# A change to a kernel

A Trainium2 kernel in Tile. Each change is traced through the code before it is run; then its result is given, and at the end why.

## The inputs

From the reference program:

~~~python
D_MODEL = 1024
BATCH = 1
SEQ = 512
DEPTH = 2
N_MEM = 256
BLOCK_Q = 128
MIX_WIDTH = D_MODEL
MEM_WIDTH = D_MODEL // 4
MAIN_WIDTH = MIX_WIDTH - MEM_WIDTH
MEM_HEADS = 4
MEM_DIM = MEM_WIDTH // MEM_HEADS
MLA_V = 64
MLA_HEADS = MAIN_WIDTH // MLA_V
MLA_NOPE = 64
MLA_ROPE = 32
MLA_QK = MLA_NOPE + MLA_ROPE
Q_LORA = 384
KV_LORA = 256
ROPE_THETA = 10000.0
MAX_POS_OFFSET = 4096
FOX_DIM = 64
FOX_HEADS = MAIN_WIDTH // FOX_DIM
EPS = 1e-6
N_A = (DEPTH + 1) // 2
N_B = DEPTH // 2
A_IN = Q_LORA + KV_LORA + MLA_ROPE + MEM_WIDTH + MIX_WIDTH
B_IN = 3 * MAIN_WIDTH + FOX_HEADS + MEM_WIDTH + MIX_WIDTH
DEPTH_2 = 1
CHUNK = 64
SSD_HEADS = 16
SSD_HEAD_DIM = 64
SSD_INNER = SSD_HEADS * SSD_HEAD_DIM
SSD_GROUPS = 2
SSD_STATE = 128
SSD_CONV = 4
SSD_SCAN_CHUNK = CHUNK
CONV_DIM = SSD_INNER + 2 * SSD_GROUPS * SSD_STATE
SB_HEADS = 16
SB_HEAD_DIM = 64
SB_INNER = SB_HEADS * SB_HEAD_DIM
SB_BLOCK = 128
N_BRANCH = 2
IN_COLS = sum(IN_SIZES)
_drawn_inputs = setup_inputs
def setup_inputs(seed=0):
    out = dict(first_inputs(seed))
    for name, value in second_inputs(seed + 1).items():
        if name != "x":
            out[name + "_2"] = value
    return out
def setup_inputs(seed=0):
    import zlib
    import numpy as np
    out = dict(_drawn_inputs(seed))
    spreads = {}
    factors = {'norm_post': 4.422,
     'mem_norm': 7.424,
     'q_norm_a': 6.038,
     'kv_norm_a': 3.917,
     'b_gate_2': 46.847,
     'conv_b_2': 17.932,
     'd_skip_2': 139.691,
     'norm_pre_2': 4.692,
     'dt_bias_2': 2.819,
     'a_log_2': 3.979,
     'ssd_norm_2': 23.935,
     'norm_post_2': 7.132}
    for name, (base, spread) in spreads.items():
        noise = np.random.default_rng([zlib.crc32(name.encode()), seed]).standard_normal(out[name].shape)
        drawn = base * np.exp(spread * noise) if base else spread * noise
        out[name] = __import__('jax').numpy.asarray(drawn.astype(out[name].dtype))
    for name, factor in factors.items():
        out[name] = (out[name] * factor).astype(out[name].dtype)
    return out
~~~

## The kernel

This version passes the check below. Parts that the changes do not touch are left out, as marked.

~~~python
from contextlib import ExitStack
import numpy as np
import concourse.bass as bass
import concourse.tile as tile
from concourse import mybir
from concourse._compat import with_exitstack
F32 = mybir.dt.float32
F32R = mybir.dt.float32r
I32 = mybir.dt.int32
AF = mybir.ActivationFunctionType
ALU = mybir.AluOpType
AX = mybir.AxisListType
S = 512
D = 1024
M = 256
KT = 8
P = 128
EPS = 1e-6
BIG = float(2.0 ** 100)
OFF = {0: 0, 1: 512, 3: 896, 2: 1024}
BANKS = ((0, 512), (512, 512), (1024, 256))
NPK = 1280
SV = {}
# ... lines 24 to 31 left out
NSV = _n
CT = {}
# ... lines 34 to 40 left out
NCT = _n
@with_exitstack
def tile_kernel(ctx: ExitStack, tc: tile.TileContext, I, out, tap=None):
    nc = tc.nc
    V, A, G, T, SY = nc.vector, nc.scalar, nc.gpsimd, nc.tensor, nc.sync
    cp = ctx.enter_context(tc.tile_pool(name="cp", bufs=1))
    wp = ctx.enter_context(tc.tile_pool(name="wp", bufs=3))
    pg = ctx.enter_context(tc.tile_pool(name="pg", bufs=55))
    wk = ctx.enter_context(tc.tile_pool(name="wk", bufs=2))
    sm = ctx.enter_context(tc.tile_pool(name="sm", bufs=4))
    ps = ctx.enter_context(tc.tile_pool(name="ps", bufs=2, space=bass.MemoryType.PSUM))
    uid = [0]
    def nm(s):
        uid[0] += 1
        return f"{s}{uid[0]}"
    def page(dt=F32):
        return pg.tile([P, S], dt, tag="page", name=nm("page"))
    def tmp(dt=F32):
        return wk.tile([P, S], dt, tag="tmp", name=nm("tmp"), bufs=6)
    def bank(tag, bufs):
        return ps.tile([P, 512], F32, tag=tag, name=nm(tag), bufs=bufs)
    def pj():
        return bank("pj", 2)
    def at():
        return bank("at", 5)
    def pvb():
        return bank("pv", 1)
    def small(n=4, dt=F32):
        return sm.tile([P, n], dt, tag=f"small{n}", name=nm("sm"), bufs=12)
    def mm(o, l, r, start, stop, skip=False):
        if skip:
            T.matmul(o, l, r, start=start, stop=stop, skip_group_check=True)
        else:
            T.matmul(o, l, r, start=start, stop=stop)
    def tt(o, a, b, op, eng=None):
        (eng or V).tensor_tensor(o, a, b, op=op)
    def stt(o, a, s, b, op0, op1):
        V.scalar_tensor_tensor(o, a, s, b, op0=op0, op1=op1)
    def hi(o, a, scale=1.0):
        A.activation(o, a, AF.Copy, scale=scale)
    def lo(o, a, h, scale=None, eng=None):
        if scale is None:
            tt(o, a, h.bitcast(F32), ALU.subtract, eng)
        else:
            stt(o, a, scale, h.bitcast(F32), ALU.mult, ALU.subtract)
    ct = cp.tile([P, NCT], F32, name="ct")
    sv = cp.tile([P, NSV], F32, name="sv")
    def svc(name, k=0):
        c = SV[name] + k
        return sv[:, c:c + 1]
    def c_(name, w):
        c = CT[name]
        return ct[:, c:c + w]
    def load_h(src):
        ts_ = [page() for _ in range(KT)]
        for k in range(KT):
            SY.dma_start(ts_[k], src[:, k * S:(k + 1) * S])
        return ts_
    hT = load_h(I["x"])
    SY.dma_start(sv, I["sv"])
    SY.dma_start(ct, I["ct"])
    pos_i = wk.tile([P, S], I32, tag="tmp", name="pos_i", bufs=6)
    SY.dma_start(pos_i, I["pos"])
    memT = [page() for _ in range(4)]
    for k in range(4):
        SY.dma_start(memT[k], I["mem"][:, k * S:(k + 1) * S])
    ident = c_("ident", P)
    cmask = c_("cmask", S)
    ones = cp.tile([P, P], F32, name="ones")
    G.memset(ones, 1.0)
    zeros = cp.tile([P, 64], F32, name="zeros")
    G.memset(zeros, 0.0)
    identR = cp.tile([P, P], F32R, name="identR")
    A.activation(identR, ident, AF.Copy)
    sbmaskR = cp.tile([P, P], F32R, name="sbmaskR")
    A.activation(sbmaskR, c_("sbmask", P), AF.Copy)
    negtriR = cp.tile([P, P], F32R, name="negtriR")
    A.activation(negtriR, c_("negtri", P), AF.Copy)
    negoneR = cp.tile([P, P], F32R, name="negoneR")
    A.activation(negoneR, ones, AF.Copy, scale=-1.0)
    VZ = []
    for i in range(3):
        pair = []
        for w in range(2):
            t = cp.tile([P, 4, 192], F32R, name=f"vz{i}_{w}")
# ... lines 126 to 129 left out
    def vz_next():
        v = VZ[vzi[0] % 3]
        vzi[0] += 1
        return v
    def vz_out(t, j0, nj):
        return t.rearrange("p j (a b) -> p j a b", b=64)[:, j0:j0 + nj, 0:3:2, :]
    wcount = [0]
    def wunit(src, n=1024):
        raw = wp.tile([P, 1024], F32, tag="wr", name=nm("wr"), bufs=3)
        h = wp.tile([P, 1024], F32R, tag="wh", name=nm("wh"), bufs=2)
        l = wp.tile([P, 1024], F32R, tag="wl", name=nm("wl"), bufs=2)
        SY.dma_start(raw[:, :n], src)
        hi(h[:, :n], raw[:, :n])
        wcount[0] += 1
        lo(l[:, :n], raw[:, :n], h[:, :n], eng=G if wcount[0] % 3 else V)
        return h, l
    def fm(po, w, X, nk=KT, base=0, stride=P, m=P, n=S):
        h, l = w
        XH, XL = X
        for k in range(nk):
            mm(po[:m, :n], h[:, base + k * stride: base + k * stride + m], XH[k][:, :n], k == 0, False)
        for k in range(nk):
            mm(po[:m, :n], l[:, base + k * stride: base + k * stride + m], XH[k][:, :n], False, False)
        for k in range(nk):
            mm(po[:m, :n], h[:, base + k * stride: base + k * stride + m], XL[k][:, :n], False, k == nk - 1)
    def proj(src, X, n=S):
        po = pj()
        fm(po, wunit(src), X, n=n)
        return po
    def rnorm(ss, n, ntok):
        nb = ntok // P
        po = pj()
        for j in range(nb):
            mm(po[:, j:j + 1], ss[:, j * P:(j + 1) * P], ones[:, 0:1], True, True)
        v = small(4)[:, :nb]
        V.tensor_scalar(v, po[:, :nb], 1.0 / n, EPS, op0=ALU.mult, op1=ALU.add)
        yi = small(4, I32)[:, :nb]
        V.tensor_scalar(yi, v.bitcast(I32), 1, None, op0=ALU.logical_shift_right)
        y = small(4, I32)[:, :nb]
        V.tensor_scalar(y, yi, -1.0, 1597463007.0, op0=ALU.mult, op1=ALU.add)
        y = y.bitcast(F32)
        for _ in range(3):
            a = small(4)[:, :nb]
            tt(a, y, y, ALU.mult)
            b = small(4)[:, :nb]
            stt(b, a, -0.5, v, ALU.mult, ALU.mult)
            y2 = small(4)[:, :nb]
            stt(y2, b, 1.5, y, ALU.add, ALU.mult)
            y = y2
        return y
    def bcast(r, ntok):
        nb = ntok // P
        d = tmp()
        d3 = d.rearrange("p (j q) -> p j q", q=P)[:, :nb]
        tt(d3, ident.unsqueeze(1).to_broadcast([P, nb, P]), r.unsqueeze(2).to_broadcast([P, nb, P]), ALU.mult)
        po = pj()
        mm(po[:, :ntok], ones, d[:, :ntok], True, True)
        return po
    def sumsq(tiles, ntok=S, src_psum=None):
        ss = None
        for t in tiles:
            q = tmp()
            A.activation(q[:, :ntok], t, AF.Square)
            if ss is None:
                ss = q
            else:
                tt(ss[:, :ntok], ss[:, :ntok], q[:, :ntok], ALU.add)
        return ss
    def normed(tiles, rb, gname, ntok=S):
        XH, XL = [], []
        for k, t in enumerate(tiles):
            f = tmp()[:, :ntok]
            stt(f, t, svc(gname, k), rb[:, :ntok], ALU.mult, ALU.mult)
            h, l = page(F32R), page(F32R)
            hi(h[:, :ntok], f)
            lo(l[:, :ntok], f, h[:, :ntok], eng=G if k % 2 else V)
            XH.append(h)
            XL.append(l)
        return XH, XL
    def q_stack(po, scale=1.0):
        t = wk.tile([P, 2, S], F32R, tag="qs", name=nm("qs"), bufs=2)
        hi(t[0:64, 0], po[0:64], scale)
        hi(t[64:128, 1], po[64:128], scale)
        stt(t[64:128, 0], po[0:64], scale, t[0:64, 0].bitcast(F32), ALU.mult, ALU.subtract)
        stt(t[0:64, 1], po[64:128], scale, t[64:128, 1].bitcast(F32), ALU.mult, ALU.subtract)
        return t
    def k_dup(po, n=S, scale=None):
        hl = wk.tile([P, 2, S], F32R, tag="hl", name=nm("hl"), bufs=1)
        t = wk.tile([P, 2, 2, S], F32R, tag="kd", name=nm("kd"), bufs=2)
        hi(hl[:, 0, :n], po[:, :n], scale or 1.0)
        lo(hl[:, 1, :n], po[:, :n], hl[:, 0, :n], scale=scale)
        for a in range(2):
            for b in range(2):
                SY.dma_start(t[64 * b:64 * b + 64, a, :, :n].bitcast(F32), hl[64 * a:64 * a + 64, :, :n].bitcast(F32))
        return t
    def v_tm(srcs, X, nj, ncol_half=4):
        ws = [wunit(s) for s in srcs]
        XH, XL = X
        slots = [vz_next(), vz_next()]
        for j0 in range(0, nj, 2):
            po = pj()
            for j in (j0, j0 + 1):
                o = po[:, (j - j0) * 256:(j - j0) * 256 + 256]
                tk = slice(j * P, (j + 1) * P)
                for ps_, (x, wi) in enumerate(((XH, 0), (XH, 1), (XL, 0))):
                    for k in range(KT):
                        w = ws[k // 4][wi][:, (k % 4) * 256:(k % 4) * 256 + 256]
                        mm(o, x[k][:, tk], w, ps_ == 0 and k == 0, ps_ == 2 and k == KT - 1)
            p4 = po.rearrange("p (j a b) -> p j a b", j=2, b=64)
            for p2 in range(2):
                zh, zl = slots[p2]
                src = p4[:, :, 2 * p2:2 * p2 + 2, :]
                hi(vz_out(zh, j0, 2), src)
                lo(vz_out(zl, j0, 2), src, vz_out(zh, j0, 2))
        return slots
    def softmax_T(scores, scale, causal):
        mx, nb, l, rl = small(4), small(4), small(4), small(4)
        if causal:
            p3, p02, p1 = page(), page(), page()
            pt = (p02[:, 0:128], p1[:, 0:256], p02[:, 128:512], p3)
        else:
            p01, p23 = page(), page()
            pt = (p01[:, :M], p01[:, M:], p23[:, :M], p23[:, M:])
        sb = None
        for i in (3, 2, 1, 0) if causal else range(4):
            n = (i + 1) * P if causal else M
            if causal:
                if i != 0:
                    sb = at()
                if i == 2:
                    s2 = sb
                sp = (s2[:, 384:512] if i == 0 else sb[:, :n])
            else:
                if i % 2 == 0:
                    sb = at()
                sp = sb[:, (i % 2) * M:(i % 2) * M + M]
            scores(i, sp, n)
            p = pt[i]
            if causal:
                V.tensor_tensor_reduce(p, sp, cmask[:, S - n:], op0=ALU.add, op1=ALU.max,
                                       accum_out=mx[:, i:i + 1], scale=1.0, scalar=-3.0e38)
                src = p
            else:
                V.tensor_reduce(mx[:, i:i + 1], sp, axis=AX.X, op=ALU.max)
                src = sp
            V.tensor_scalar(nb[:, i:i + 1], mx[:, i:i + 1], -scale, None, op0=ALU.mult)
            A.activation(p, src, AF.Exp, bias=nb[:, i:i + 1], scale=scale, accum_out=l[:, i:i + 1])
            V.reciprocal(rl[:, i:i + 1], l[:, i:i + 1])
            V.tensor_scalar(p, p, rl[:, i:i + 1], None, op0=ALU.mult)
        PH, PL = [], []
        if causal:
            groups = (((2,), 2, 256), ((1, 3), 1, 512), ((0,), 0, 512))
        else:
            groups = (((0,), 0, 512), ((1,), 1, 512))
        for js, bi, w in groups:
            tb = at()
            for j in js:
                for i in range(j if causal else 0, 4):
                    c = OFF[j] + (i - j) * P - bi * 512 if causal else i * P
                    T.transpose(tb[:, c:c + P], pt[i][:, j * P:(j + 1) * P], ident)
            h, l2 = page(F32R), page(F32R)
            hi(h[:, :w], tb[:, :w])
            lo(l2[:, :w], tb[:, :w], h[:, :w])
            PH.append(h)
            PL.append(l2)
        if causal:
            PH.reverse()
            PL.reverse()
        return PH, PL
    def pv_acc(pv, vz, a, PH, PL, causal, first, last):
        zh, zl = vz
        js = range(4) if causal else range(2)
        seq = []
        for j in js:
            if causal:
                bi, c, w, q0 = OFF[j] // 512, OFF[j] % 512, S - j * P, j * P
            else:
                bi, c, w, q0 = j, 0, S, 0
            vs = slice(64 * a, 64 * a + P)
            for z, p in ((zh, PH), (zl, PH), (zh, PL)):
                seq.append((pv[:, q0:q0 + w], z[:, j, vs], p[bi][:, c:c + w]))
        for n, (o, l, r) in enumerate(seq):
            mm(o, l, r, first and n == 0, last and n == len(seq) - 1)
    def gated(pv, sg2):
        f = tmp()
        stt(f, pv, 0.5, sg2, ALU.mult, ALU.mult)
        h, l = page(F32R), page(F32R)
        hi(h, f)
        lo(l, f, h, eng=G)
        return h, l
    def silu2(po, o=None):
        t = tmp()
        A.activation(t, po, AF.Tanh, scale=0.5)
        o = o or page()
        stt(o, t, 1.0, po, ALU.add, ALU.mult)
        return o
    pos_f = tmp()
    V.tensor_copy(pos_f, pos_i)
    rope = []
    for w in ("a", "b"):
# ... lines 330 to 332 left out
        V.tensor_scalar(kk, u, 12582912.0, None, op0=ALU.add)
        V.tensor_scalar(kk, kk, 12582912.0, None, op0=ALU.subtract)
# ... lines 335 to 341 left out
        if w == "a":
            G.memset(r[0:64], 1.0)
        else:
            G.memset(r[64:128], 1.0)
        rope.append(r)
    mem_t = [memT[k // 2][:, (k % 2) * M:(k % 2) * M + M] for k in range(KT)]
    ss = sumsq(mem_t, M)
    rb = bcast(rnorm(ss, D, M), M)
    mn = [page(F32R) for _ in range(8)]
    MX = tuple([mn[4 * w + k // 2][:, (k % 2) * M:(k % 2) * M + M] for k in range(KT)] for w in range(2))
    for k in range(KT):
        f = tmp()[:, :M]
        stt(f, mem_t[k], svc("memn", k), rb[:, :M], ALU.mult, ALU.mult)
        hi(MX[0][k], f)
        lo(MX[1][k], f, MX[0][k])
    hsave = [tc.dram_tile([P, KT * S], F32, name=f"hsave{i}") for i in range(2)]
    def residual(X, wsrc, gname, src, dst):
        os, ss = [], None
        hT = load_h(src)
        for n in range(KT):
            po = proj(wsrc[n], X)
            o = page()
            A.activation(o, po, AF.Copy)
            q = tmp()
            A.activation(q, po, AF.Square)
            if ss is None:
                ss = q
            else:
                tt(ss, ss, q, ALU.add)
            os.append(o)
        rb = bcast(rnorm(ss, D, S), S)
        for k in range(KT):
            stt(os[k], os[k], svc(gname, k), rb, ALU.mult, ALU.mult)
            tt(os[k], hT[k], os[k], ALU.add)
            SY.dma_start(dst[:, k * S:(k + 1) * S], os[k])
        return os
    def prenorm(hT, gname):
        ss = sumsq(hT)
        rb = bcast(rnorm(ss, D, S), S)
        return normed(hT, rb, gname)
    def mem_attention(layer, qsrc, X, Y, sg):
        km = []
        for p2 in range(2):
            po = proj(I["wm"][layer * 4 + p2], MX, n=M)
            km.append(k_dup(po, M))
        vm = v_tm([I["wm"][layer * 4 + 2], I["wm"][layer * 4 + 3]], MX, 2)
        for p2 in range(2):
            qs = q_stack(proj(qsrc[p2], X))
            pv = pvb()
            for a in range(2):
                def scores(i, sp, n):
                    mm(sp, qs[:, a, i * P:(i + 1) * P], km[p2][:, a, 0, :M], True, False)
                    mm(sp, qs[:, a, i * P:(i + 1) * P], km[p2][:, a, 1, :M], False, True)
                PH, PL = softmax_T(scores, 0.125, False)
                pv_acc(pv, vm[p2], a, PH, PL, False, a == 0, a == 1)
            Y[6 + p2] = gated(pv, sg[6 + p2])
    X = prenorm(hT, "pre0")
    if tap:
        for k in range(KT):
            tap(f"xa{k}", X[0][k].bitcast(F32))
    cq = []
    for n in range(3):
        o = page()
        A.activation(o, proj(I["wa"][n], X), AF.Copy)
        cq.append(o)
    ckv = []
    for n in range(2):
        o = page()
        A.activation(o, proj(I["wa"][3 + n], X), AF.Copy)
        ckv.append(o)
    po = pj()
    fm(po, wunit(I["wkr"], 512), X, stride=64, m=64)
    kr = tmp()
    tt(kr[0:64], po[0:64], rope[1][0:64], ALU.mult)
    po = pj()
    mm(po, c_("fold", P)[0:64], kr[0:64], True, True)
    krh = [page(F32R), page(F32R)]
    hi(krh[0], po)
    lo(krh[1], po, krh[0])
    def k_slots():
        kt = [wk.tile([P, 2, 2, S], F32R, tag="kd", name=f"ks{i}", bufs=2) for i in range(2)]
        return [kt[i // 2][:, i % 2] for i in range(4)]
    sg = [silu2(proj(I["wa"][7 + n], X)) for n in range(8)]
    Y = [None] * 8
    mem_attention(0, [I["wa"][5], I["wa"][6]], X, Y, sg)
    KS = k_slots()
    for i in range(4):
        r = slice(64, 128) if i % 2 == 0 else slice(0, 64)
        for w in range(2):
            SY.dma_start(KS[i][r, w].bitcast(F32), krh[w][r].bitcast(F32))
    cqn = normed(cq, bcast(rnorm(sumsq(cq), 384, S), S), "qn")
    ckvn = normed(ckv, bcast(rnorm(sumsq(ckv), 256, S), S), "kvn")
    sc_a = float(np.float32(96 ** -0.5))
    for g in range(3):
        wkv = wunit(I["wkvu"][g])
        slots = [vz_next(), vz_next()]
        for j0 in (0, 2):
            po = pj()
            for j in (j0, j0 + 1):
                o = po[:, (j - j0) * 256:(j - j0) * 256 + 256]
                tk = slice(j * P, (j + 1) * P)
# ... lines 443 to 452 left out
        for p2 in range(2):
# ... lines 454 to 463 left out
            for a in range(2):
                po = pj()
                fm(po, wq, cqn, nk=3, base=a * 384)
                f = tmp()
                tt(f, po, rope[a], ALU.mult)
                qs = wk.tile([P, 2, S], F32R, tag="qs", name=nm("qa"), bufs=2)
                hi(qs[:, 0], f)
                lo(qs[:, 1], f, qs[:, 0], eng=G)
                ks = KS[(2 * pr + a) % 4]
                def scores(i, sp, n):
                    q = slice(i * P, (i + 1) * P)
                    mm(sp, qs[:, 0, q], ks[:, 0, :n], True, False)
                    mm(sp, qs[:, 0, q], ks[:, 1, :n], False, False)
                    mm(sp, qs[:, 1, q], ks[:, 0, :n], False, True)
                PH, PL = softmax_T(scores, sc_a, True)
                pv_acc(pv, slots[p2], a, PH, PL, True, a == 0, a == 1)
            Y[pr] = gated(pv, sg[pr])
    hT = residual(([y[0] for y in Y], [y[1] for y in Y]), [I["wo"][n] for n in range(8)], "post0", I["x"], hsave[0])
    if tap:
        for k in range(KT):
            tap(f"ha{k}", hT[k])
    def softplus(z, rows):
        e, u, p_ = tmp()[:rows], tmp()[:rows], tmp()[:rows]
        V.tensor_scalar(e, z, 40.0, None, op0=ALU.min)
        A.activation(e, e, AF.Exp)
        A.activation(u, e, AF.Ln, bias=1.0)
        tt(u, u, z, ALU.max)
        V.tensor_scalar(p_, e, -1.0 / 6, None, op0=ALU.mult)
        for cst in (1.0 / 5, -1.0 / 4, 1.0 / 3, -1.0 / 2, 1.0):
            stt(p_, p_, cst, e, ALU.add, ALU.mult)
        m = wk.tile([P, S], I32, tag="tmp", name=nm("msk"), bufs=6)[:rows]
        V.tensor_scalar(m, e, 0.0625, None, op0=ALU.is_lt)
        V.copy_predicated(u, m, p_)
        return u
    X = prenorm(hT, "pre1")
    po = pj()
    fm(po, wunit(I["wf"], 96), X, stride=12, m=12)
    z = tmp()
    V.tensor_scalar(z[:12], po[:12], svc("bf")[:12], -1.0, op0=ALU.add, op1=ALU.mult)
    sp_ = softplus(z[:12], 12)
    fc = tmp()
    V.tensor_tensor_scan(fc[:12], sp_, sp_, 0.0, ALU.add, ALU.bypass)
    FR, FB = page(F32R), page()
    A.activation(FR, c_("frow", 1).to_broadcast([P, S]), AF.Copy)
    V.tensor_copy(FB, c_("fcol", 1).to_broadcast([P, S]))
    hi(FR[0:12], fc[:12])
    lo(FR[32:44], fc[:12], FR[0:12])
    A.activation(FB[64:76], FR[0:12].bitcast(F32), AF.Copy, scale=-1.0)
    A.activation(FB[96:108], FR[32:44].bitcast(F32), AF.Copy, scale=-1.0)
    sg = [silu2(proj(I["wb"][20 + n], X)) for n in range(8)]
    Y = [None] * 8
    mem_attention(1, [I["wb"][18], I["wb"][19]], X, Y, sg)
    for g in range(3):
        slots = v_tm([I["wb"][12 + 2 * g], I["wb"][13 + 2 * g]], X, 4)
        for p2 in range(2):
            pr = g * 2 + p2
            kd = k_dup(proj(I["wb"][6 + pr], X))
            qs = q_stack(proj(I["wb"][pr], X), 0.125)
            pv = pvb()
            for a in range(2):
                hd = 2 * pr + a
                fl = tmp(F32R)
                V.tensor_scalar(fl, FB, c_("fsel", 12)[:, hd:hd + 1], None, op0=ALU.mult)
                def scores(i, sp, n):
                    q = slice(i * P, (i + 1) * P)
                    mm(sp, qs[:, a, q], kd[:, a, 0, :n], True, False)
                    mm(sp, qs[:, a, q], kd[:, a, 1, :n], False, False)
                    mm(sp, fl[:, q], FR[:, :n], False, True)
                PH, PL = softmax_T(scores, 1.0, True)
                pv_acc(pv, slots[p2], a, PH, PL, True, a == 0, a == 1)
            Y[pr] = gated(pv, sg[pr])
    hT = residual(([y[0] for y in Y], [y[1] for y in Y]), [I["wo"][8 + n] for n in range(8)], "post1", hsave[0], hsave[1])
    if tap:
        for k in range(KT):
            tap(f"hb{k}", hT[k])
    X = prenorm(hT, "pre2")
    WC = I["wc"]
    po = pj()
    fm(po, wunit(I["wdt"], 128), X, stride=16, m=16)
    z = tmp()
    V.tensor_scalar(z[:16], po[:16], svc("dtb")[:16], None, op0=ALU.add)
    dt = softplus(z[:16], 16)
    na = small(1)
    A.activation(na[:16], svc("alog")[:16], AF.Exp)
    da = tmp()
    V.tensor_scalar(da[:16], dt, na[:16], -1.0, op0=ALU.mult, op1=ALU.mult)
    AR = [page() for _ in range(3)]
# ... lines 551 to 553 left out
    AHL = [page(F32R) for _ in range(3)]
    for (base, w), t in zip(BANKS, AHL):
# ... lines 556 to 558 left out
    sel = cp.tile([P, 16], F32R, name="sel")
# ... lines 560 to 564 left out
    nA = cp.tile([P, 4, 16], F32, name="nA")
    A.activation(nA, tb[:, 0:64].rearrange("p (j h) -> p j h", h=16), AF.Copy, scale=-1.0)
    dtT = cp.tile([P, 4, 16], F32, name="dtT")
    V.tensor_copy(dtT, tb[:, 64:128].rearrange("p (j h) -> p j h", h=16))
    cvh = cp.tile([P, 60], F32, name="cvh")
    V.tensor_scalar(cvh, sv[:, SV["convw"]:SV["convw"] + 60], 0.5, None, op0=ALU.mult)
    def conv(n):
        po = proj(WC[8 + n], X)
        acc = tmp()
        A.activation(acc, po, AF.Identity, bias=cvh[:, 48 + n:49 + n], scale=cvh[:, n * 4 + 3:n * 4 + 4])
        for d in (1, 2, 3):
            stt(acc[:, d:], po[:, :S - d], cvh[:, n * 4 + 3 - d:n * 4 + 4 - d], acc[:, d:], ALU.mult, ALU.add)
        t = tmp()
        A.activation(t, acc, AF.Tanh)
        o = page()
        stt(o, t, 1.0, acc, ALU.add, ALU.mult)
        return o
    BC = []
# ... lines 583 to 586 left out
        lo(l, o, h, eng=G)
        BC.append((h, l))
    GM = []
    for g in range(2):
        (bh, bl), (chh, cl) = BC[g], BC[2 + g]
        gm = [page() for _ in range(3)]
        for js, base, w in (((0,), 0, 512), ((1, 3), 512, 512), ((2,), 1024, 256)):
            tb = at()
            for j in js:
# ... lines 596 to 600 left out
                mm(o, bl[:, q], chh[:, j * P:], False, True)
            A.activation(gm[base // 512][:, :w], tb[:, :w], AF.Copy)
        for j in range(4):
            b = gm[OFF[j] // 512][:, OFF[j] % 512:OFF[j] % 512 + P]
            G.affine_select(b, b, pattern=[[1, P]], compare_op=ALU.is_ge, fill=0.0, base=0, channel_multiplier=-1)
        GM.append(gm)
    xs = [conv(n) for n in range(8)]
    sz = [silu2(proj(WC[n], X)) for n in range(8)]
    if tap:
        tap("dt", dt)
        tap("dtT", dtT)
        tap("nA", nA)
        for k in range(KT):
            tap(f"xs{k}", xs[k])
    gy = []
    for g in range(4):
        slots = [vz_next(), vz_next()]
        for j0 in (0, 2):
# ... lines 619 to 632 left out
        for p2 in range(2):
            pr = 2 * g + p2
            pv = pvb()
            for a in range(2):
                hd = 2 * pr + a
                PH, PL = [], []
                for js, bi, w in (((0,), 0, 512), ((1, 3), 1, 512), ((2,), 2, 256)):
# ... lines 640 to 647 left out
                    tt(e, e, GM[hd // 8][bi][:, :w], ALU.mult, G if bi else V)
                    h, l = page(F32R), page(F32R)
                    hi(h[:, :w], e)
                    lo(l[:, :w], e, h[:, :w], eng=V if bi else G)
                    PH.append(h)
                    PL.append(l)
                pv_acc(pv, slots[p2], a, PH, PL, True, a == 0, a == 1)
            y = tmp()
            stt(y, xs[pr], svc("dskip", pr), pv, ALU.mult, ALU.add)
            stt(sz[pr], y, 0.5, sz[pr], ALU.mult, ALU.mult)
    if tap:
        for k in range(KT):
            tap(f"gy{k}", sz[k])
    YH, YL = [], []
    for g in range(2):
        ts_ = sz[4 * g:4 * g + 4]
        rb = bcast(rnorm(sumsq(ts_), 512, S), S)
        for k in range(4):
            f = tmp()
            stt(f, ts_[k], svc("ssdn", 4 * g + k), rb, ALU.mult, ALU.mult)
            h, l = page(F32R), page(F32R)
            hi(h, f)
            lo(l, f, h, eng=G)
            YH.append(h)
            YL.append(l)
    bgh = cp.tile([P, 16], F32, name="bgh")
    V.tensor_scalar(bgh, sv[:, SV["bgate"]:SV["bgate"] + 16], 0.5, None, op0=ALU.mult)
    m1 = []
    for n in range(8):
        t = tmp()
        A.activation(t, proj(WC[52 + n], X), AF.Tanh, bias=bgh[:, n:n + 1], scale=0.5)
        po = proj(I["wp"][n], (YH, YL))
        o = page()
        stt(o, t, 1.0, po, ALU.add, ALU.mult)
        m1.append(o)
    ob = []
    A.preload_act_table_set("natural_log_exp_and_others")
    for g in range(4):
        slots = v_tm([WC[36 + 2 * g], WC[37 + 2 * g]], X, 4)
        for p2 in range(2):
            pr = 2 * g + p2
            qd = k_dup(proj(WC[20 + pr], X), scale=0.125)
            kst = q_stack(proj(WC[28 + pr], X))
            pv = pvb()
            for a in range(2):
                zb, SH, SL = [], [], []
                for js, base, w in (((0,), 0, 512), ((1, 3), 512, 512), ((2,), 1024, 256)):
                    b = at()
                    zb.append(b)
# ... lines 697 to 714 left out
                PH, PL = [None] * 3, [None] * 3
# ... lines 716 to 733 left out
            o = page()
            A.activation(o, pv, AF.Copy)
            ob.append(o)
    if tap:
        for k in range(KT):
            tap(f"ob{k}", ob[k])
    Y = []
    for n in range(8):
        s2 = silu2(proj(WC[44 + n], X), tmp())
        Y.append(gated(ob[n], s2))
    YY = ([y[0] for y in Y], [y[1] for y in Y])
    ZH, ZL = [], []
    for n in range(8):
        t = tmp()
        A.activation(t, proj(WC[60 + n], X), AF.Tanh, bias=bgh[:, 8 + n:9 + n], scale=0.5)
        po = proj(I["wp"][8 + n], YY)
        m2 = tmp()
        stt(m2, t, 1.0, po, ALU.add, ALU.mult)
        tt(m2, m2, m1[n], ALU.add)
        h, l = page(F32R), page(F32R)
        hi(h, m2, 0.5)
        lo(l, m2, h, scale=0.5)
        ZH.append(h)
        ZL.append(l)
    residual((ZH, ZL), [I["wp"][16 + n] for n in range(8)], "post2", hsave[1], out)
def _units(w, cols=P):
    k, n = w.shape
    return np.ascontiguousarray(
        w.reshape(k // P, P, n // cols, cols).transpose(2, 1, 0, 3).reshape(n // cols, P, -1)
    )
def _vunits(w):
    n = w.shape[1]
    return np.ascontiguousarray(
        w.reshape(2, 4, P, n // 256, 256).transpose(3, 0, 2, 1, 4).reshape(2 * (n // 256), P, 1024)
    )
def _cols(v):
    return v.reshape(-1, P).T
def _constants():
# ... lines 772 to 793 left out
    return c
def prepare(x, mem, positions, norm_pre, norm_post, mem_norm, w_mem_kv, w_out, w_in_a, q_norm_a,
            kv_norm_a, w_q_up_a, w_kv_up_a, w_in_b, b_f, norm_pre_2, w_in_2, b_gate_2, conv_w_2,
            conv_b_2, dt_bias_2, a_log_2, d_skip_2, ssd_norm_2, w_ssd_proj_2, w_sb_proj_2, w_out_2,
# ... lines 798 to 802 left out
    sv = np.zeros((P, NSV), np.float32)
    def put(name, v):
        sv[:v.shape[0], SV[name]:SV[name] + v.shape[1]] = v
# ... lines 806 to 824 left out
    wa = w_in_a[0]
    a["wa"] = _units(np.concatenate([wa[:, :640], wa[:, 672:]], 1))
    kr = wa[:, 640:672]
# ... lines 828 to 842 left out
    wb = w_in_b[0]
# ... lines 844 to 852 left out
def kernel(**inputs):
# ... lines 854 to 857 left out
    ins = {
        n: nc.dram_tensor(f"in_{n}_dram", a.shape, mybir.dt.from_np(a.dtype), kind="ExternalInput").ap()
        for n, a in arrays.items()
    }
    out = nc.dram_tensor("out_0_dram", (P, KT * S), F32, kind="ExternalOutput").ap()
# ... lines 863 to 868 left out
~~~

## The check

Each version is built for the chip and then run in the instruction-level simulator with its race detector on. The run must end, and the outputs must be finite and agree with the reference within bounds. A version can fail by a data race, a semaphore race, a deadlock, NaN or inf, wrong values, a read of memory that it has not written, or a refusal by the build. The simulator fills memory that was never written with NaN and refuses most reads of bytes that still belong to an earlier tile. Tile gives a tile its slot at its first write; tiles of one tag take their slots in the order in which the code first writes them, while other ready work may be reordered; a deadlock over slots is found when the kernel is built. The race detector takes semaphore waits and drains, with what follows from them, as order. Queue order serves between TensorE's matmuls and transposes, except in the row-tile case below; on another engine it does not order a compute instruction's write after an earlier compute instruction's read, whatever the distance. It also counts as data races, when nothing orders them, two engines on one PSUM bank and 32-partition quadrant, reads included; two matmuls from different row tiles of one tiling mode into one bank and quadrant; and two Pool instructions in which different Q7 cores both read or both write the same 16 partitions, the cores being counted from each operand's start partition. A wait on an engine's compute instruction covers its earlier compute instructions. Most reads of SBUF or PSUM bytes last written under another tensor's name are refused, padding included.

## Change 1, to the kernel above

~~~diff
--- before.py
+++ after.py
@@ -96,14 +96,11 @@
         for k in range(KT):
             SY.dma_start(ts_[k], src[:, k * S:(k + 1) * S])
         return ts_
+    SY.dma_start(sv, I["sv"])
     hT = load_h(I["x"])
-    SY.dma_start(sv, I["sv"])
     SY.dma_start(ct, I["ct"])
     pos_i = wk.tile([P, S], I32, tag="tmp", name="pos_i", bufs=6)
     SY.dma_start(pos_i, I["pos"])
-    memT = [page() for _ in range(4)]
-    for k in range(4):
-        SY.dma_start(memT[k], I["mem"][:, k * S:(k + 1) * S])
     ident = c_("ident", P)
     cmask = c_("cmask", S)
     ones = cp.tile([P, P], F32, name="ones")
@@ -147,11 +144,10 @@
         h, l = w
         XH, XL = X
         for k in range(nk):
-            mm(po[:m, :n], h[:, base + k * stride: base + k * stride + m], XH[k][:, :n], k == 0, False)
-        for k in range(nk):
-            mm(po[:m, :n], l[:, base + k * stride: base + k * stride + m], XH[k][:, :n], False, False)
-        for k in range(nk):
-            mm(po[:m, :n], h[:, base + k * stride: base + k * stride + m], XL[k][:, :n], False, k == nk - 1)
+            c = base + k * stride
+            mm(po[:m, :n], h[:, c:c + m], XH[k][:, :n], k == 0, False)
+            mm(po[:m, :n], l[:, c:c + m], XH[k][:, :n], False, False)
+            mm(po[:m, :n], h[:, c:c + m], XL[k][:, :n], False, k == nk - 1)
     def proj(src, X, n=S):
         po = pj()
         fm(po, wunit(src), X, n=n)
@@ -185,7 +181,7 @@
         po = pj()
         mm(po[:, :ntok], ones, d[:, :ntok], True, True)
         return po
-    def sumsq(tiles, ntok=S, src_psum=None):
+    def sumsq(tiles, ntok=S, eng=None):
         ss = None
         for t in tiles:
             q = tmp()
@@ -193,8 +189,30 @@
             if ss is None:
                 ss = q
             else:
-                tt(ss[:, :ntok], ss[:, :ntok], q[:, :ntok], ALU.add)
+                tt(ss[:, :ntok], ss[:, :ntok], q[:, :ntok], ALU.add, eng)
         return ss
+    def gained(tiles, gname):
+        XH, XL = [], []
+        for k, t in enumerate(tiles):
+            h, l = page(F32R), page(F32R)
+            hi(h, t, svc(gname, k))
+            lo(l, t, h, scale=svc(gname, k))
+            XH.append(h)
+            XL.append(l)
+        return XH, XL
+    def prenorm(hT, gname):
+        X = gained(hT, gname)
+        r = rnorm(sumsq(hT, eng=G), D, S)
+        rb = page()
+        A.activation(rb, bcast(r, S), AF.Copy)
+        return X, rb, r
+    def scaled(po, rb, n=S, c=None):
+        o = tmp()[:, :n]
+        if c is None:
+            tt(o, po[:, :n], rb[:, :n], ALU.mult)
+        else:
+            stt(o, po[:, :n], c, rb[:, :n], ALU.mult, ALU.mult)
+        return o
     def normed(tiles, rb, gname, ntok=S):
         XH, XL = [], []
         for k, t in enumerate(tiles):
@@ -206,23 +224,23 @@
             XH.append(h)
             XL.append(l)
         return XH, XL
-    def q_stack(po, scale=1.0):
+    def q_stack(x):
         t = wk.tile([P, 2, S], F32R, tag="qs", name=nm("qs"), bufs=2)
-        hi(t[0:64, 0], po[0:64], scale)
-        hi(t[64:128, 1], po[64:128], scale)
-        stt(t[64:128, 0], po[0:64], scale, t[0:64, 0].bitcast(F32), ALU.mult, ALU.subtract)
-        stt(t[0:64, 1], po[64:128], scale, t[64:128, 1].bitcast(F32), ALU.mult, ALU.subtract)
+        hi(t[0:64, 0], x[0:64])
+        hi(t[64:128, 1], x[64:128])
+        lo(t[64:128, 0], x[0:64], t[0:64, 0])
+        lo(t[0:64, 1], x[64:128], t[64:128, 1])
         return t
-    def k_dup(po, n=S, scale=None):
+    def k_dup(x, n=S):
         hl = wk.tile([P, 2, S], F32R, tag="hl", name=nm("hl"), bufs=1)
         t = wk.tile([P, 2, 2, S], F32R, tag="kd", name=nm("kd"), bufs=2)
-        hi(hl[:, 0, :n], po[:, :n], scale or 1.0)
-        lo(hl[:, 1, :n], po[:, :n], hl[:, 0, :n], scale=scale)
+        hi(hl[:, 0, :n], x[:, :n])
+        lo(hl[:, 1, :n], x[:, :n], hl[:, 0, :n], eng=G)
         for a in range(2):
             for b in range(2):
                 SY.dma_start(t[64 * b:64 * b + 64, a, :, :n].bitcast(F32), hl[64 * a:64 * a + 64, :, :n].bitcast(F32))
         return t
-    def v_tm(srcs, X, nj, ncol_half=4):
+    def v_tm(srcs, X, nj, r):
         ws = [wunit(s) for s in srcs]
         XH, XL = X
         slots = [vz_next(), vz_next()]
@@ -238,9 +256,10 @@
             p4 = po.rearrange("p (j a b) -> p j a b", j=2, b=64)
             for p2 in range(2):
                 zh, zl = slots[p2]
-                src = p4[:, :, 2 * p2:2 * p2 + 2, :]
-                hi(vz_out(zh, j0, 2), src)
-                lo(vz_out(zl, j0, 2), src, vz_out(zh, j0, 2))
+                for j in (j0, j0 + 1):
+                    src = p4[:, j - j0, 2 * p2:2 * p2 + 2, :]
+                    hi(vz_out(zh, j, 1)[:, 0], src, r[:, j:j + 1])
+                    lo(vz_out(zl, j, 1)[:, 0], src, vz_out(zh, j, 1)[:, 0], scale=r[:, j:j + 1])
         return slots
     def softmax_T(scores, scale, causal):
         mx, nb, l, rl = small(4), small(4), small(4), small(4)
@@ -344,16 +363,26 @@
         else:
             G.memset(r[64:128], 1.0)
         rope.append(r)
-    mem_t = [memT[k // 2][:, (k % 2) * M:(k % 2) * M + M] for k in range(KT)]
-    ss = sumsq(mem_t, M)
-    rb = bcast(rnorm(ss, D, M), M)
-    mn = [page(F32R) for _ in range(8)]
-    MX = tuple([mn[4 * w + k // 2][:, (k % 2) * M:(k % 2) * M + M] for k in range(KT)] for w in range(2))
-    for k in range(KT):
-        f = tmp()[:, :M]
-        stt(f, mem_t[k], svc("memn", k), rb[:, :M], ALU.mult, ALU.mult)
-        hi(MX[0][k], f)
-        lo(MX[1][k], f, MX[0][k])
+    mem_ = {}
+    def memory(tiles):
+        mt = [tiles[k // 2][:, (k % 2) * M:(k % 2) * M + M] for k in range(KT)]
+        mh, ml = [page(F32R) for _ in range(4)], [page(F32R) for _ in range(4)]
+        MX = tuple([m[k // 2][:, (k % 2) * M:(k % 2) * M + M] for k in range(KT)] for m in (mh, ml))
+        for k in range(KT):
+            hi(MX[0][k], mt[k], svc("memn", k))
+            lo(MX[1][k], mt[k], MX[0][k], scale=svc("memn", k))
+        if not mem_:
+            r = cp.tile([P, 4], F32, name="rmem")
+            V.tensor_copy(r[:, 0:2], rnorm(sumsq(mt, M, eng=G), D, M))
+            rb = cp.tile([P, M], F32, name="rbmem")
+            A.activation(rb, bcast(r[:, 0:2], M)[:, :M], AF.Copy)
+            mem_["r"], mem_["rb"] = r, rb
+        return MX
+    def load_mem():
+        ts_ = [page() for _ in range(4)]
+        for k in range(4):
+            SY.dma_start(ts_[k], I["mem"][:, k * S:(k + 1) * S])
+        return ts_
     hsave = [tc.dram_tile([P, KT * S], F32, name=f"hsave{i}") for i in range(2)]
     def residual(X, wsrc, gname, src, dst):
         os, ss = [], None
@@ -372,21 +401,24 @@
         rb = bcast(rnorm(ss, D, S), S)
         for k in range(KT):
             stt(os[k], os[k], svc(gname, k), rb, ALU.mult, ALU.mult)
-            tt(os[k], hT[k], os[k], ALU.add)
+            tt(os[k], hT[k], os[k], ALU.add, G if k % 2 else V)
             SY.dma_start(dst[:, k * S:(k + 1) * S], os[k])
         return os
-    def prenorm(hT, gname):
-        ss = sumsq(hT)
-        rb = bcast(rnorm(ss, D, S), S)
-        return normed(hT, rb, gname)
-    def mem_attention(layer, qsrc, X, Y, sg):
+    def mem_kv(layer, MX):
         km = []
         for p2 in range(2):
             po = proj(I["wm"][layer * 4 + p2], MX, n=M)
-            km.append(k_dup(po, M))
-        vm = v_tm([I["wm"][layer * 4 + 2], I["wm"][layer * 4 + 3]], MX, 2)
+            km.append(k_dup(scaled(po, mem_["rb"], M), M))
+        vm = v_tm([I["wm"][layer * 4 + 2], I["wm"][layer * 4 + 3]], MX, 2, mem_["r"])
+        return km, vm
+    def raw(pv):
+        o = page()
+        A.activation(o, pv, AF.Copy)
+        return o
+    def mem_attention(km, vm, qsrc, X, rb):
+        O = []
         for p2 in range(2):
-            qs = q_stack(proj(qsrc[p2], X))
+            qs = q_stack(scaled(proj(qsrc[p2], X), rb))
             pv = pvb()
             for a in range(2):
                 def scores(i, sp, n):
@@ -394,43 +426,45 @@
                     mm(sp, qs[:, a, i * P:(i + 1) * P], km[p2][:, a, 1, :M], False, True)
                 PH, PL = softmax_T(scores, 0.125, False)
                 pv_acc(pv, vm[p2], a, PH, PL, False, a == 0, a == 1)
-            Y[6 + p2] = gated(pv, sg[6 + p2])
-    X = prenorm(hT, "pre0")
-    if tap:
-        for k in range(KT):
-            tap(f"xa{k}", X[0][k].bitcast(F32))
+            O.append(raw(pv))
+        return O
+    def gate(O, srcs, X, rb):
+        YH, YL = [], []
+        for n in range(8):
+            h, l = gated(O[n], silu2(scaled(proj(srcs[n], X), rb), tmp()))
+            YH.append(h)
+            YL.append(l)
+        return YH, YL
+    X, rb, r = prenorm(hT, "pre0")
     cq = []
     for n in range(3):
         o = page()
-        A.activation(o, proj(I["wa"][n], X), AF.Copy)
+        tt(o, proj(I["wa"][n], X), rb, ALU.mult)
         cq.append(o)
     ckv = []
     for n in range(2):
         o = page()
-        A.activation(o, proj(I["wa"][3 + n], X), AF.Copy)
+        tt(o, proj(I["wa"][3 + n], X), rb, ALU.mult)
         ckv.append(o)
     po = pj()
     fm(po, wunit(I["wkr"], 512), X, stride=64, m=64)
     kr = tmp()
     tt(kr[0:64], po[0:64], rope[1][0:64], ALU.mult)
+    tt(kr[0:64], kr[0:64], rb[0:64], ALU.mult)
     po = pj()
     mm(po, c_("fold", P)[0:64], kr[0:64], True, True)
     krh = [page(F32R), page(F32R)]
     hi(krh[0], po)
     lo(krh[1], po, krh[0])
-    def k_slots():
-        kt = [wk.tile([P, 2, 2, S], F32R, tag="kd", name=f"ks{i}", bufs=2) for i in range(2)]
-        return [kt[i // 2][:, i % 2] for i in range(4)]
-    sg = [silu2(proj(I["wa"][7 + n], X)) for n in range(8)]
-    Y = [None] * 8
-    mem_attention(0, [I["wa"][5], I["wa"][6]], X, Y, sg)
-    KS = k_slots()
+    kt = [wk.tile([P, 2, 2, S], F32R, tag="kd", name=f"ks{i}", bufs=2) for i in range(2)]
+    KS = [kt[i // 2][:, i % 2] for i in range(4)]
     for i in range(4):
-        r = slice(64, 128) if i % 2 == 0 else slice(0, 64)
+        rr = slice(64, 128) if i % 2 == 0 else slice(0, 64)
         for w in range(2):
-            SY.dma_start(KS[i][r, w].bitcast(F32), krh[w][r].bitcast(F32))
+            SY.dma_start(KS[i][rr, w].bitcast(F32), krh[w][rr].bitcast(F32))
     cqn = normed(cq, bcast(rnorm(sumsq(cq), 384, S), S), "qn")
     ckvn = normed(ckv, bcast(rnorm(sumsq(ckv), 256, S), S), "kvn")
+    O = []
     sc_a = float(np.float32(96 ** -0.5))
     for g in range(3):
         wkv = wunit(I["wkvu"][g])
@@ -468,7 +502,7 @@
                 tt(f, po, rope[a], ALU.mult)
                 qs = wk.tile([P, 2, S], F32R, tag="qs", name=nm("qa"), bufs=2)
                 hi(qs[:, 0], f)
-                lo(qs[:, 1], f, qs[:, 0], eng=G)
+                lo(qs[:, 1], f, qs[:, 0])
                 ks = KS[(2 * pr + a) % 4]
                 def scores(i, sp, n):
                     q = slice(i * P, (i + 1) * P)
@@ -477,8 +511,12 @@
                     mm(sp, qs[:, 1, q], ks[:, 0, :n], False, True)
                 PH, PL = softmax_T(scores, sc_a, True)
                 pv_acc(pv, slots[p2], a, PH, PL, True, a == 0, a == 1)
-            Y[pr] = gated(pv, sg[pr])
-    hT = residual(([y[0] for y in Y], [y[1] for y in Y]), [I["wo"][n] for n in range(8)], "post0", I["x"], hsave[0])
+            O.append(raw(pv))
+    km, vm = mem_kv(0, memory(load_mem()))
+    O += mem_attention(km, vm, I["wa"][5:7], X, rb)
+    Y = gate(O, I["wa"][7:15], X, rb)
+    km, vm = mem_kv(1, memory(load_mem()))
+    hT = residual(Y, [I["wo"][n] for n in range(8)], "post0", I["x"], hsave[0])
     if tap:
         for k in range(KT):
             tap(f"ha{k}", hT[k])
@@ -495,11 +533,12 @@
         V.tensor_scalar(m, e, 0.0625, None, op0=ALU.is_lt)
         V.copy_predicated(u, m, p_)
         return u
-    X = prenorm(hT, "pre1")
+    X, rb, r = prenorm(hT, "pre1")
     po = pj()
     fm(po, wunit(I["wf"], 96), X, stride=12, m=12)
     z = tmp()
-    V.tensor_scalar(z[:12], po[:12], svc("bf")[:12], -1.0, op0=ALU.add, op1=ALU.mult)
+    tt(z[:12], po[:12], rb[:12], ALU.mult)
+    V.tensor_scalar(z[:12], z[:12], svc("bf")[:12], -1.0, op0=ALU.add, op1=ALU.mult)
     sp_ = softplus(z[:12], 12)
     fc = tmp()
     V.tensor_tensor_scan(fc[:12], sp_, sp_, 0.0, ALU.add, ALU.bypass)
@@ -510,15 +549,13 @@
     lo(FR[32:44], fc[:12], FR[0:12])
     A.activation(FB[64:76], FR[0:12].bitcast(F32), AF.Copy, scale=-1.0)
     A.activation(FB[96:108], FR[32:44].bitcast(F32), AF.Copy, scale=-1.0)
-    sg = [silu2(proj(I["wb"][20 + n], X)) for n in range(8)]
-    Y = [None] * 8
-    mem_attention(1, [I["wb"][18], I["wb"][19]], X, Y, sg)
+    O = []
     for g in range(3):
-        slots = v_tm([I["wb"][12 + 2 * g], I["wb"][13 + 2 * g]], X, 4)
+        slots = v_tm([I["wb"][12 + 2 * g], I["wb"][13 + 2 * g]], X, 4, r)
         for p2 in range(2):
             pr = g * 2 + p2
-            kd = k_dup(proj(I["wb"][6 + pr], X))
-            qs = q_stack(proj(I["wb"][pr], X), 0.125)
+            kd = k_dup(scaled(proj(I["wb"][6 + pr], X), rb))
+            qs = q_stack(scaled(proj(I["wb"][pr], X), rb, c=0.125))
             pv = pvb()
             for a in range(2):
                 hd = 2 * pr + a
@@ -531,17 +568,20 @@
                     mm(sp, fl[:, q], FR[:, :n], False, True)
                 PH, PL = softmax_T(scores, 1.0, True)
                 pv_acc(pv, slots[p2], a, PH, PL, True, a == 0, a == 1)
-            Y[pr] = gated(pv, sg[pr])
-    hT = residual(([y[0] for y in Y], [y[1] for y in Y]), [I["wo"][8 + n] for n in range(8)], "post1", hsave[0], hsave[1])
+            O.append(raw(pv))
+    O += mem_attention(km, vm, I["wb"][18:20], X, rb)
+    Y = gate(O, I["wb"][20:28], X, rb)
+    hT = residual(Y, [I["wo"][8 + n] for n in range(8)], "post1", hsave[0], hsave[1])
     if tap:
         for k in range(KT):
             tap(f"hb{k}", hT[k])
-    X = prenorm(hT, "pre2")
+    X, rb, r = prenorm(hT, "pre2")
     WC = I["wc"]
     po = pj()
     fm(po, wunit(I["wdt"], 128), X, stride=16, m=16)
     z = tmp()
-    V.tensor_scalar(z[:16], po[:16], svc("dtb")[:16], None, op0=ALU.add)
+    tt(z[:16], po[:16], rb[:16], ALU.mult)
+    V.tensor_scalar(z[:16], z[:16], svc("dtb")[:16], None, op0=ALU.add)
     dt = softplus(z[:16], 16)
     na = small(1)
     A.activation(na[:16], svc("alog")[:16], AF.Exp)
@@ -569,7 +609,7 @@
     cvh = cp.tile([P, 60], F32, name="cvh")
     V.tensor_scalar(cvh, sv[:, SV["convw"]:SV["convw"] + 60], 0.5, None, op0=ALU.mult)
     def conv(n):
-        po = proj(WC[8 + n], X)
+        po = scaled(proj(WC[8 + n], X), rb)
         acc = tmp()
         A.activation(acc, po, AF.Identity, bias=cvh[:, 48 + n:49 + n], scale=cvh[:, n * 4 + 3:n * 4 + 4])
         for d in (1, 2, 3):
@@ -605,7 +645,6 @@
             G.affine_select(b, b, pattern=[[1, P]], compare_op=ALU.is_ge, fill=0.0, base=0, channel_multiplier=-1)
         GM.append(gm)
     xs = [conv(n) for n in range(8)]
-    sz = [silu2(proj(WC[n], X)) for n in range(8)]
     if tap:
         tap("dt", dt)
         tap("dtT", dtT)
@@ -652,19 +691,21 @@
                     PH.append(h)
                     PL.append(l)
                 pv_acc(pv, slots[p2], a, PH, PL, True, a == 0, a == 1)
-            y = tmp()
-            stt(y, xs[pr], svc("dskip", pr), pv, ALU.mult, ALU.add)
-            stt(sz[pr], y, 0.5, sz[pr], ALU.mult, ALU.mult)
+            stt(xs[pr], xs[pr], svc("dskip", pr), pv, ALU.mult, ALU.add)
+    for n in range(8):
+        s2 = silu2(scaled(proj(WC[n], X), rb), tmp())
+        stt(xs[n], xs[n], 0.5, s2, ALU.mult, ALU.mult)
+    sz = xs
     if tap:
         for k in range(KT):
             tap(f"gy{k}", sz[k])
     YH, YL = [], []
     for g in range(2):
         ts_ = sz[4 * g:4 * g + 4]
-        rb = bcast(rnorm(sumsq(ts_), 512, S), S)
+        rbg = bcast(rnorm(sumsq(ts_), 512, S), S)
         for k in range(4):
             f = tmp()
-            stt(f, ts_[k], svc("ssdn", 4 * g + k), rb, ALU.mult, ALU.mult)
+            stt(f, ts_[k], svc("ssdn", 4 * g + k), rbg, ALU.mult, ALU.mult)
             h, l = page(F32R), page(F32R)
             hi(h, f)
             lo(l, f, h, eng=G)
@@ -672,22 +713,14 @@
             YL.append(l)
     bgh = cp.tile([P, 16], F32, name="bgh")
     V.tensor_scalar(bgh, sv[:, SV["bgate"]:SV["bgate"] + 16], 0.5, None, op0=ALU.mult)
-    m1 = []
-    for n in range(8):
-        t = tmp()
-        A.activation(t, proj(WC[52 + n], X), AF.Tanh, bias=bgh[:, n:n + 1], scale=0.5)
-        po = proj(I["wp"][n], (YH, YL))
-        o = page()
-        stt(o, t, 1.0, po, ALU.add, ALU.mult)
-        m1.append(o)
     ob = []
     A.preload_act_table_set("natural_log_exp_and_others")
     for g in range(4):
-        slots = v_tm([WC[36 + 2 * g], WC[37 + 2 * g]], X, 4)
+        slots = v_tm([WC[36 + 2 * g], WC[37 + 2 * g]], X, 4, r)
         for p2 in range(2):
             pr = 2 * g + p2
-            qd = k_dup(proj(WC[20 + pr], X), scale=0.125)
-            kst = q_stack(proj(WC[28 + pr], X))
+            qd = k_dup(scaled(proj(WC[20 + pr], X), rb, c=0.125))
+            kst = q_stack(scaled(proj(WC[28 + pr], X), rb))
             pv = pvb()
             for a in range(2):
                 zb, SH, SL = [], [], []
@@ -737,15 +770,19 @@
     if tap:
         for k in range(KT):
             tap(f"ob{k}", ob[k])
-    Y = []
+    m1 = []
     for n in range(8):
-        s2 = silu2(proj(WC[44 + n], X), tmp())
-        Y.append(gated(ob[n], s2))
-    YY = ([y[0] for y in Y], [y[1] for y in Y])
+        t = tmp()
+        A.activation(t, scaled(proj(WC[52 + n], X), rb), AF.Tanh, bias=bgh[:, n:n + 1], scale=0.5)
+        po = proj(I["wp"][n], (YH, YL))
+        o = page()
+        stt(o, t, 1.0, po, ALU.add, ALU.mult)
+        m1.append(o)
+    YY = gate(ob, WC[44:52], X, rb)
     ZH, ZL = [], []
     for n in range(8):
         t = tmp()
-        A.activation(t, proj(WC[60 + n], X), AF.Tanh, bias=bgh[:, 8 + n:9 + n], scale=0.5)
+        A.activation(t, scaled(proj(WC[60 + n], X), rb), AF.Tanh, bias=bgh[:, 8 + n:9 + n], scale=0.5)
         po = proj(I["wp"][8 + n], YY)
         m2 = tmp()
         stt(m2, t, 1.0, po, ALU.add, ALU.mult)
~~~

### Trace

**Step 1. The hunks, in order.**
- `sv` is loaded before `hT`, and the four `memT` pages are no longer loaded at the start.
- `fm` interleaves its three products per `k`, into one `pj` bank.
- `sumsq` takes `eng`. `gained`, a new `prenorm` and `scaled` are added (tags `page`, `tmp`, `small4`, `pj`).
- `q_stack` and `k_dup` take SBUF operands. `k_dup` puts its low part on Pool (tags `qs`, `hl`, `kd`).
- `v_tm` takes `r` and evacuates per token block into `VZ`.
- `memory` and `load_mem` replace the memory block. `rmem` and `rbmem` are added to `cp`.
- `residual` alternates its add between Pool and Vector.
- `mem_kv` is split from `mem_attention`. `raw` and `gate` are new.
- Layer A: attention comes before the memory heads, and gates come late. `mem_kv(1, ...)` is placed before `residual`.
- Layer B: the `mem_attention` call moves after the loop over `g`, with `km, vm` made earlier.
- Third layer: `rb` scaling, late `silu2`, `m1` moved after the `ob` loop, and `rbg` renamed.

**Step 2. Loads.** `svc("pre0", k)` is first read in `gained`, after `SY.dma_start(sv, I["sv"])` writes `sv`. Tile derives that wait from the access. `load_mem` writes all four pages before `memory` reads them. Closed.

**Step 3. `fm`.** With nk = 8: at k = 0 the first product has start True and the next two False. At k = 4 all three are False. At k = 7 only the third has stop True. One group occupies one bank and its first matmul starts it. For nk = 3 the stop falls at k = 2. The sum is the same set of products. Closed.

**Step 4. Does deferring the rms factor keep the values?** `gained` gives h + l = t·gain, so a projection lacks the factor 1/rms per token. In feature-major outputs tokens lie on the free axis, and `rb` is [P, S] from `bcast`. `scaled` multiplies by it. In `v_tm` tokens lie on partitions, so `r[:, j:j + 1]` is the right factor. `r` from `rnorm` is a `small4` tile with 12 buffers, and that tag is a concern.

**Step 5. How long does that `r` live?** In layer B, `r` is read by `v_tm` at g = 0, 1 and 2. Each `softmax_T` creates four `small(4)` tiles (`mx, nb, l, rl`). After g = 0 there have been four calls, so 16 tiles. With 12 slots, the 12th tile after `r` needs `r`'s slot, while `r` is still to be read at g = 1. Even if slots are taken from whichever is free, the other 11 recycle and only `r` stays held, so a free-list allocator goes on; a strict ring would stall. The Tile page describes slots allocated from a free pool, so this does not settle the verdict.

**Step 6. Operands.** `hi(h, t, svc(...))` gives an ACTIVATE a [P, 1] scale, which the Trainium skill's ScalarE page allows. `lo(..., scale=svc(...))` is `scalar_tensor_tensor` on Vector with a pointer scalar. Pool work in `sumsq(eng=G)`, `k_dup` and `residual` has SBUF operands only; in `k_dup`, `scaled` has already left PSUM. In `v_tm`, `src` is [P, 2, 64] and `vz_out(zh, j, 1)[:, 0]` is [P, 2, 64]. These agree.

**Step 7. Tag `kd` in layer A.** `kt` is two tiles of tag `kd` with bufs=2, so both slots are held through the MLA loop. `mem_kv(0, ...)` comes after that loop, and its two `k_dup` tiles take the slots when the last `scores` has read `KS`. `mem_attention` for layer 0 reads them. Next, `mem_kv(1, ...)` makes two more `kd` tiles, whose slots become free after layer 0's memory scores. All these waits point backward. Closed for layer A.

**Step 8. Who releases layer 1's `km`?** The two tiles in `km` after `mem_kv(1, memory(load_mem()))` occupy both `kd` slots. Their only readers are the matmuls `km[p2][:, a, 0, :M]` and `km[p2][:, a, 1, :M]` in `O += mem_attention(km, vm, I["wb"][18:20], X, rb)`, placed after the whole `for g in range(3)` loop.

Inside that loop the first trip, g = 0 and p2 = 0, runs `kd = k_dup(scaled(proj(I["wb"][6 + pr], X), rb))`. Its `t = wk.tile([P, 2, 2, S], ..., tag="kd", ..., bufs=2)` is a third live tile. Its first write, a DMA, needs a slot that only the later `mem_attention` can free.

**Step 9. Could the scheduler run the memory attention first?** Its scores need `qs = q_stack(scaled(proj(qsrc[p2], X), rb))` of tag `qs`, bufs=2. Tiles of one tag are first written in code order. The loop makes six `qs` tiles before it: pr = 0 and pr = 1 can take the two slots, while pr = 2 needs the release of pr = 0's. That release needs the scores at pr = 0, which read `kd[:, a, 0, :n]`, the tile with no slot. The memory heads' `qs` are the seventh and eighth, so neither can be written.

The cycle is therefore: `kd` of pr = 0 waits on release of `km[0]`; that waits on the memory scores; they wait on the seventh `qs`; that waits on the scores at pr = 0; those wait on `kd` of pr = 0. The single `pv` bank has the same code order and adds another link for the memory outputs. No reordering breaks it.

**Step 10. `VZ` in the same span.** `vm` holds two of the three `VZ` entries, taken by `vz_next`. The loop's `v_tm` at g = 0 takes the third entry and then the first of `vm`'s; g = 1 takes the other one and the third again. These are fixed tiles, so the write is merely ordered, and the later `pv_acc(pv, vm[p2], ...)` would read layer B's values. That is a second fault, giving finite wrong values, but it can appear only if the kernel gets built and run.

**Step 11. Remaining places.** `rmem` and `rbmem` add about 1 KiB per partition to `cp`. The sum cannot be formed, since rope and other allocations are left out. In the third layer `k_dup` results are consumed within each `pr`, so `kd` rotates there. `sz = xs` is written in place after its last reader. `rbg` keeps `rb` intact for the later gates. `m1` is made while `YH, YL` stay held longer: at the `ob` loop X 16 and YH/YL 16 with `rb` 1 and `ob` up to 8 make 41 pages, leaving 14 of 55. The inner pages of that loop are partly left out, so no claim is made.

**Step 12. Weighing.** The `kd` cycle is certain on every schedule that keeps the first-write order, and it is met while slots are assigned, before anything runs. The overwritten `vm` would give wrong values but comes later. The `small4` lifetime and the space growth are only possible troubles. The forecast is that the build finds a deadlock over the `kd` slots in layer B.

Verdict before the run: it deadlocks (chance of passing: 3 in 100).

### Result

The version deadlocked.

~~~text
DeadlockException: Deadlock detected!
Tile kd834_3699 (needed by I-3702, InstDMACopy from kernel.py::241) is waiting for a slot of tag 'kd' of pool 'wk' (bufs=2); all of that tag's slots are held by kd682_2912, kd689_2953.
Tile hl888_3942 (needed by I-3944, InstActivation from kernel.py::80) is waiting for a slot of tag 'hl' of pool 'wk' (bufs=1); all of that tag's slots are held by hl833_3698.
Tile pj946_4279 (needed by I-4286, InstMatmult from kernel.py::74) is waiting for a slot of tag 'pj' of pool 'ps' (bufs=2); all of that tag's slots are held by pj944_4165, pj945_4222.
Tile wh1003_4525 (needed by I-4528, InstActivation from kernel.py::80) is waiting for a slot of tag 'wh' of pool 'wp' (bufs=2); all of that tag's slots are held by wh948_4281, wh955_4322.
Tile wr1059_4773 (needed by I-4776, InstDMACopy from kernel.py::138) is waiting for a slot of tag 'wr' of pool 'wp' (bufs=3); all of that tag's slots are held by wr1002_4524, wr1009_4565, wr1056_4767.
If the tiles on a line above must be live at the same time, raise bufs= for their tag or give some of them another tag.
  line 900, in kernel: with tile.TileContext(nc) as tc:
~~~

## Trying a fix

Steps 8 and 9 found this. The holders kd682_2912 and kd689_2953 are layer 1's `km`; kd834_3699 is layer B's first `kd`. Making `km, vm` after layer B's loop removes this hold, and also step 10's overwriting of `vm`.

~~~diff
--- before.py
+++ after.py
@@ -516,5 +516,4 @@
     O += mem_attention(km, vm, I["wa"][5:7], X, rb)
     Y = gate(O, I["wa"][7:15], X, rb)
-    km, vm = mem_kv(1, memory(load_mem()))
     hT = residual(Y, [I["wo"][n] for n in range(8)], "post0", I["x"], hsave[0])
     if tap:
@@ -570,4 +569,5 @@
                 pv_acc(pv, slots[p2], a, PH, PL, True, a == 0, a == 1)
             O.append(raw(pv))
+    km, vm = mem_kv(1, memory(load_mem()))
     O += mem_attention(km, vm, I["wb"][18:20], X, rb)
     Y = gate(O, I["wb"][20:28], X, rb)
~~~

Every `kd` tile is now read before a later one needs its slot, and no `v_tm` lies between `vm` and its readers. The late memory block adds 12 pages to at most 25 from `X`, `rb`, `FR`, `FB` and `O`, below 55. The remaining risk is the third layer: holding `YH` and `YL` leaves about 15 pages inside the `ob` loop, whose inner lines are partly left out. A pass is more likely than not. Chance of passing: 72 in 100.

The patched version passed the check.

The run confirms that no slot deadlock remains and that the check's values, races and page counts hold; the patched version was not run on a chip. The patch cures the fault. It gives up the early `mem_kv(1, ...)`, whose work could overlap layer A's `residual` and the following `prenorm`. Calling `mem_attention` before the `g` loop would also shorten the hold and keep that placement.

## Why change 1 failed

Tile gives a tile its slot at its first write, and tiles of one tag are first written in code order. A further tile of a tag whose slots are all held by tiles that only code after that tile's first write can release therefore stops the build, unless that later code can run early. The rule is the check's stated Tile behaviour; the counts come from the code. Before the change, `km` was built and read inside one `mem_attention` call ahead of the loop.

On a chip. The build stops while the instructions are being ordered, so no program exists and nothing reaches a chip.

The trace in hindsight. Steps 8 and 9 decided it: two `kd` tiles live across the loop, a third requested inside, and the `qs` order closing the cycle. The message confirms the tag, the two holders and the copy that waits.

Step 5's doubt over `r` is settled: the patched version still passes `r` to `v_tm` at g = 0, 1 and 2 and builds, so a strict ring is not what happens. The absence of `small4` from the message says nothing, because the loop stalls before its first `softmax_T` can write. Step 10's second fault is real in the printed code: `vm` takes two `VZ` entries, and g = 0 and g = 1 overwrite them. No run showed it; the patched version lacks it, since `vm` is made after the loop's last `v_tm`. Step 11 left the page count open over left-out lines; the pass shows that the 55 pages are enough.

To carry over. When a tile is produced ahead of a loop and read only behind it, count the tiles of that tag live across the loop, together with those that the loop itself needs, against `bufs`, then check whether the first-write order of the reader's own tags lets it run early. Do the same by hand for fixed rotating buffers such as `VZ`, where reuse overwrites instead of stalling.
